# A change to a kernel

A Trainium2 kernel in raw Bass. Each change is traced through the code before it is run; then its result is given, and at the end why.

## The inputs

From the reference program:

~~~python
D_MODEL = 1024
BATCH = 1
SEQ = 1024
DEPTH = 1
DEC_BATCH = 1
DEC_SEQ = 64
PAST_LEN = 1024
CHUNK = 64
N_PAST_CHUNKS = 8
ATTN_REACH = N_PAST_CHUNKS * CHUNK
BAND = (N_PAST_CHUNKS + 1) * CHUNK
N_HEADS_A = 8
HEAD_DIM_A = 64
D_ATTN = N_HEADS_A * HEAD_DIM_A
REL_CLIP = 256
N_REL = 2 * REL_CLIP + 1
ATTN_SCALE = HEAD_DIM_A ** -0.5
N_HEADS_B = 4
DK_B = 128
DV_B = 128
D_RNN = N_HEADS_B * DK_B
IN_WIDTHS = (D_ATTN, D_ATTN, D_ATTN, D_RNN, D_RNN, D_RNN, D_RNN, D_MODEL, D_MODEL)
D_IN = sum(IN_WIDTHS)
IN_SPLITS = tuple(sum(IN_WIDTHS[:i + 1]) for i in range(len(IN_WIDTHS) - 1))
PEER_HEADS = 8
N_KEYS = 128
N_EXPERTS = N_KEYS * N_KEYS
PEER_HALF = 128
PEER_TOPK = 16
PEER_BLOCK = 128
EPS = 1e-6
kernel_name = 'streaming_hybrid_bandattn_hgrn2_peer'
_drawn_inputs = setup_inputs
def setup_inputs(seed: int = 0) -> dict:
    key = jax.random.key(seed)
    ks = jax.random.split(key, 20)
    def nrm(k, shape, scale):
        return jax.random.normal(k, shape, jnp.float32) * scale
    a_len = min(ATTN_REACH, PAST_LEN)
    return {
        'x_prompt': nrm(ks[0], (BATCH, SEQ, D_MODEL), 1.0),
        'x_sample': nrm(ks[1], (DEC_BATCH, DEC_SEQ, D_MODEL), 1.0),
        'cache_attn_k': nrm(ks[2], (DEPTH, DEC_BATCH, a_len, N_HEADS_A, HEAD_DIM_A), 1.0),
        'cache_attn_v': nrm(ks[3], (DEPTH, DEC_BATCH, a_len, N_HEADS_A, HEAD_DIM_A), 1.0),
        'state_hgrn': nrm(ks[4], (DEPTH, DEC_BATCH, N_HEADS_B, DK_B, DV_B), 0.5),
        'norm_mix': 1.0 + nrm(ks[5], (DEPTH, D_MODEL), 0.05),
        'w_in': nrm(ks[6], (DEPTH, D_MODEL, D_IN), D_MODEL ** -0.5),
        'rel_bias': nrm(ks[7], (DEPTH, N_HEADS_A, N_REL), 0.2),
        'lb_logits': nrm(ks[8], (DEPTH + 1, D_RNN), 0.1),
        'hgrn_norm': 1.0 + nrm(ks[9], (DEPTH, N_HEADS_B, DV_B), 0.05),
        'w_branch_a': nrm(ks[10], (DEPTH, D_ATTN, D_MODEL), D_ATTN ** -0.5),
        'w_branch_b': nrm(ks[11], (DEPTH, D_RNN, D_MODEL), D_RNN ** -0.5),
        'w_out': nrm(ks[12], (DEPTH, D_MODEL, D_MODEL), D_MODEL ** -0.5),
        'norm_ffn': 1.0 + nrm(ks[13], (DEPTH, D_MODEL), 0.05),
        'peer_query': nrm(ks[14], (DEPTH, D_MODEL, PEER_HEADS * 2 * PEER_HALF), D_MODEL ** -0.5),
        'peer_subkeys': nrm(ks[15], (DEPTH, 2, PEER_HEADS, N_KEYS, PEER_HALF), PEER_HALF ** -0.5),
        'peer_u': nrm(ks[16], (DEPTH, N_EXPERTS, D_MODEL), D_MODEL ** -0.5),
        'peer_v': nrm(ks[17], (DEPTH, N_EXPERTS, D_MODEL), PEER_HEADS ** -0.5),
        'norm_final': 1.0 + nrm(ks[18], (D_MODEL,), 0.05),
    }
def setup_inputs(seed=0):
    import zlib
    import numpy as np
    out = dict(_drawn_inputs(seed))
    spreads = {}
    factors = {'rel_bias': 3.104}
    for name, (base, spread) in spreads.items():
        noise = np.random.default_rng([zlib.crc32(name.encode()), seed]).standard_normal(out[name].shape)
        drawn = base * np.exp(spread * noise) if base else spread * noise
        out[name] = jnp.asarray(drawn.astype(out[name].dtype))
    for name, factor in factors.items():
        out[name] = (out[name] * factor).astype(out[name].dtype)
    return out
~~~

## The kernel

This version passes the check below. Parts that the changes do not touch are left out, as marked.

~~~python
from contextlib import ExitStack
import concourse.bass as bass
from concourse import mybir
F32 = mybir.dt.float32
U32 = mybir.dt.uint32
ALU = mybir.AluOpType
ACT = mybir.ActivationFunctionType
AX = mybir.AxisListType.X
P = 128
D = 1024
DK = D // P
SEQ = 1024
DEC = 64
CH = 64
HA = 8
DA = 512
CB = DA // P
HB = 4
EPS = 1e-6
NREL = 513
# ... lines 21 to 29 left out
NL = 6
LEVELS = [32, 16, 8, 4, 2, 1]
SAMPLE = 8
GROUPS = [[(0, 128, 0)], [(1, 128, 0), (2, 128, 128)], [(3, 128, 0), (4, 128, 128)],
          [(5, 128, 0), (6, 128, 128)], [(SAMPLE, 64, 0), (7, 128, 64)]]
NG = len(GROUPS)
NT = sum(len(g) for g in GROUPS)
WG = 256
MOST = max(len(g) for g in GROUPS)
# ... lines 39 to 44 stand in the diff
ALL_ON_PE = "IF"
NONE_ON_PE = "BDEGH"
LEAD = 16
HELD = 11
def width(g):
    return sum(t[1] for t in GROUPS[g])
# ... lines 51 to 60 left out
    return sum(len(t) for t in GROUPS[:g])
def slices(g):
# ... lines 63 to 72 left out
    before = [(s, x) for s, costs in zip("ABCDEFGHI", (a, b, c, d, e, f, gg, h, [4.0])) for x in costs]
# ... lines 74 to 100 left out
def order():
    work = units()
    for stage, _ in slices(0)[0][:slices(0)[1]]:
# ... lines 104 to 107 left out
    for g in range(NG):
# ... lines 109 to 111 left out
        last = m + sum(heads_in(t[0]) for t in GROUPS[g])
# ... lines 113 to 121 left out
        for q, stage, _ in todo[at:]:
# ... lines 123 to 157 left out
def slot_table():
    rows, _ = row_table()
    free_from = rows.index((tops - 1, "u", tops - 1, 0))
    last = {s: -R + s - HELD if s >= HELD else s - 2 * R for s in range(R)}
    uses = [0] * R
    slot, turn, prev = [], [], []
# ... lines 164 to 169 left out
        last[s] = n
# ... lines 171 to 180 left out
    for g, _, it in order():
# ... lines 182 to 188 left out
        for _ in left:
            raise AssertionError("slices are left")
def plan_projections():
    blocks, sets, products, parts = [], [], [], {}
    count = [0, 0]
    def add(g, stage, pair, w, nk, c0, kind, what):
        t = len(sets)
        mine = []
# ... lines 197 to 199 left out
        first = len(products)
# ... lines 201 to 209 left out
    for g in range(NG):
# ... lines 211 to 213 left out
        for i in range(2):
            add(g, "D", 0, "w_in", 8, 3584 + 512 * i, "fm", "gate")
            add(g, "D", 1, "w_a", 4, 512 * i, "fm", "branch")
        add(g, "E", 0, "w_in", 8, 1536, "fm", "f")
        add(g, "E", 1, "w_in", 8, 2560, "fm", "qb")
        add(g, "E", 0, "w_in", 8, 2048, "tm", "i")
        add(g, "E", 1, "w_in", 8, 3072, "tm", "g")
        for i in range(2):
            add(g, "G", 0, "w_in", 8, 4608 + 512 * i, "fm", "gate")
            add(g, "G", 1, "w_b", 4, 512 * i, "fm", "branch")
        for i in range(2):
            add(g, "H", i, "w_out", 8, 512 * i, "tm", "o")
# ... lines 226 to 237 stand in the diff
            last_product[b] = end - 1 if b == mine[-1] else first
    by_stage = {}
    for n, pr in enumerate(products):
        by_stage.setdefault((pr[0], pr[1]), []).append(n)
    set_ends = {}
    for _, _, _, first, end in sets:
        set_ends.setdefault(products[first][:2], []).append(end - 1)
    att = [(g, h, ti) for g in range(NG) for h in range(HA) for ti in range(len(GROUPS[g]))]
# ... lines 246 to 265 left out
    sk_scr = nc.dram_tensor("sk_scr", (P, 16 * P), F32, kind="Internal").ap()
# ... lines 267 to 269 left out
    with ExitStack() as ctx:
        def sb(name, shape, dt=F32):
            return ctx.enter_context(nc.sbuf_tensor(name, shape, dt))
        def sem(name):
            return ctx.enter_context(nc.semaphore(name))
        PS = ctx.enter_context(nc.psum_tensor("PS", [P, 8, 512], F32))
# ... lines 276 to 278 left out
        ident = masks[:, NL, :]
        sel = sb("sel", [P, DEC])
        gain_mix = sb("gain_mix", [P, DK])
        lbl = sb("lbl", [P, 2, HB])
        lb = sb("lb", [P, HB])
        one_lb = sb("one_lb", [P, HB])
# ... lines 285 to 293 left out
        wring = sb("wring", [P, NW, 2048])
        S_tile = sb("S_tile", [P, HB, 2, P])
        S_mid = sb("S_mid", [P, HB, P])
        ss = sb("ss", [P, 8])
# ... lines 298 to 300 left out
        arena = sb("arena", [P, 20 * WG + 7680])
        ring = sb("ring", [P, R, D])
# ... lines 303 to 310 left out
        def cut(ap, *shape):
            names = "abcd"[:len(shape)]
            if len(shape) == 1:
                return ap
            return ap.rearrange(f"p ({' '.join(names)}) -> p {' '.join(names)}", **dict(zip(names, shape)))
        def part(at, *shape):
            n = 1
            for k in shape:
                n *= k
            return cut(arena[:, 20 * WG + at:20 * WG + at + n], *shape)
# ... lines 321 to 340 left out
        E = part(0, NL + 1, HB, P)
# ... lines 342 to 346 left out
        kdT = part(6784, P)
        ob = part(6912, HB, P)
        ssq = part(7424, HB)
        rsq = part(7428, HB)
        elast = part(7432, HB, 2)
        junk = part(7440, P)
        qp = part(0, 2 * PH, WG)
        s1 = part(5120, 2, 2, P)
        def top_buffers(at):
            return (at(0, 2, P), at(256, TOPK, TOPK), at(512, TOPK * TOPK), at(768, 2, TOPK, TOPK),
                    at(1280, 2, TOPK), at(1312, 2, TOPK), at(1344, TOPK), at(1360, 2, TOPK), at(1392, 2, TOPK),
# ... lines 358 to 363 stand in the diff
                n *= k
            return cut(held[:, at:at + n], *shape)
        held_s1 = ring[:, HELD:HELD + 2, :].rearrange("p a b -> p (a b)").rearrange("p (h a b) -> p h a b", h=PH, a=2)
        top_part = top_buffers(lambda at, *shape: part(5888 + at, *shape))
        top_held = top_buffers(in_held)
        def top_of(o):
            return top_held if o < tops else top_part
# ... lines 371 to 385 stand in the diff
            "x_in", "n_sq", "n_ms", "n_rt", "n_rs", "xn_ready", "tr_ready")]
        tr_free = sem("tr_free")
        kc_in, vc_in, kt_tr, kt_cp, kv_out = [sem(n) for n in ("kc_in", "vc_in", "kt_tr", "kt_cp", "kv_out")]
        bias_in = [sem("bias_in0"), sem("bias_in1")]
        at_sc, at_biased, at_max, at_exp, at_pT, at_ptc, at_pv, at_rinv, at_oa = [sem(n) for n in (
            "at_sc", "at_biased", "at_max", "at_exp", "at_pT", "at_ptc", "at_pv", "at_rinv", "at_oa")]
        oT_tr, oT_cp = sem("oT_tr"), sem("oT_cp")
        f_fg, f_ln = sem("f_fg"), sem("f_ln")
        hg_D, hg_E, hg_kq, hg_L, hg_at, hg_red, hg_kdT, hg_kdc, hg_st, hg_S, hg_o, hg_oc, hg_ms, hg_rt, hg_ob, \
            hg_oT, hg_obc, st_out = [sem(n) for n in (
                "hg_D", "hg_E", "hg_kq", "hg_L", "hg_at", "hg_red", "hg_kdT", "hg_kdc", "hg_st", "hg_S", "hg_o",
                "hg_oc", "hg_ms", "hg_rt", "hg_ob", "hg_oT", "hg_obc", "st_out")]
        h_out = sem("h_out")
        skT_in, tk_sc, tk_cp, tk_done, tk_cv, tk_exp = [sem(n) for n in (
            "skT_in", "tk_sc", "tk_cp", "tk_done", "tk_cv", "tk_exp")]
        gain_in, gf_in, rel_mid, gh_in, acc_clear, folded = [sem(n) for n in (
            "gain_in", "gf_in", "rel_mid", "gh_in", "acc_clear", "folded")]
        xt_in = [sem("xt_in0"), sem("xt_in1")]
        xp_made = sem("xp_made")
        row_in = [sem(f"row_in{r}") for r in range(R)]
        dve_used, pe_used = sem("dve_used"), sem("pe_used")
        diag_made, v_added = sem("diag_made"), sem("v_added")
        e_gelu, e_w, e_sq, e_ms, e_rt, e_y, y_out, e_rs = [sem(n) for n in (
# ... lines 409 to 427 left out
        def freed(n):
            _, pair, base, first, _ = sets[products[n][2]]
            return pj_free[pair], base + n - first + 1
# ... lines 431 to 440 left out
        kt_before = {g: sum(len(k_tiles[q]) for q in range(g)) for g in range(NG + 1)}
# ... lines 442 to 444 left out
        def _(sp):
            for ti, (tid, rows, _) in enumerate(GROUPS[0]):
# ... lines 447 to 460 stand in the diff
            sp.wait_ge(kv_out, 32 * 5)
            sp.wait_ge(st_out, 32)
            sp.wait_ge(y_out, 16 * 9)
        @block.gpsimd
        def _(pool):
            pool.memset(ident, 0.0).then_inc(consts, 1)
            pool.wait_ge(consts, 1)
            pool.affine_select(out=ident, in_=ident, compare_op=ALU.not_equal, fill=1.0, base=0,
# ... lines 469 to 476 left out
            pool.wait_ge(relE, 1)
            pool.dma_start(rel_line[:, 0:767], rel[:, 0:767]).then_inc(rel_mid, 16)
            pool.wait_ge(rel_mid, 16)
            pool.dma_start(rel_scr, bass.AP(rel_line.tensor, 127, [[768, HA], [-1, P], [1, WIN]])).then_inc(rel_out, 16)
# ... lines 481 to 503 left out
            for n, (m, kind, q, k) in enumerate(rows_in):
# ... lines 505 to 510 left out
                if PREV[n] is not None:
# ... lines 512 to 514 left out
                pool.indirect_dma_start(
                    ring[:, SLOT[n], :], None, u_tab if kind == "u" else v_tab,
                    bass.IndirectOffsetOnAxis(ap=idx[:, at:at + 1], axis=0)).then_inc(row_in[SLOT[n]], 16)
        @block.tensor
        def _(pe):
            def product(n, j, u, done, act_in):
# ... lines 521 to 529 stand in the diff
                for k in range(4):
                    kk = 4 * j + k
                    if kind == "fm":
                        W = width(g)
                        mm = pe.matmul(place(n, W)[:, u], w[:, k, (2 * i + u) * P:(2 * i + u + 1) * P], act_in[:, kk, 0:W],
                                       start=(kk == 0 and u == 0), stop=(kk == end), skip_group_check=True)
                    else:
                        _, rows, c0 = GROUPS[g][i]
                        mm = pe.matmul(place(n)[0:rows], act_in[:, kk, c0:c0 + rows], w[:, k, :],
                                       start=(kk == 0), stop=(kk == end), skip_group_check=True)
                if done:
                    mm.then_inc(pj_ready, 1)
            def turn_rows(g, s, ti):
                tid, rows, c0 = GROUPS[g][ti]
                pe.wait_ge(xn_ready, norm_no[g, s, ti] + 1)
                for half in range(2):
# ... lines 546 to 548 left out
                    for k in range(4):
                        kk = 4 * half + k
                        mm = pe.transpose(PS[:, m % 4, k * P:k * P + rows], xn[0:rows, ti, kk * P:(kk + 1) * P],
                                          ident[0:rows, 0:rows])
                    mm.then_inc(tr_ready, 1)
            pe.wait_ge(consts, 2)
            def mix(g):
                tiles = GROUPS[g]
                nt = len(tiles)
                W = width(g)
# ... lines 559 to 567 left out
                for n in set_ends[g, "B"][-2:]:
                    pe.wait_ge(*freed(n))
# ... lines 570 to 572 left out
                for i, (src, rows) in enumerate(turns):
                    for c in range(CB):
                        mm = pe.transpose(PS[0:rows, i, c * P:(c + 1) * P], src[:, c, 0:rows], ident[:, :])
                    mm.then_inc(kt_tr, 1)
                if g == SG:
                    pe.wait_ge(kc_in, 16)
                    for t in range(4):
                        i = len(turns) + t
                        if i >= 4:
                            pe.wait_ge(kt_cp, kt + i - 3)
                        for c in range(CB):
# ... lines 584 to 600 stand in the diff
                def keys_of(ti):
                    tid, rows, _ = tiles[ti]
                    if tid == SAMPLE:
# ... lines 604 to 607 left out
                def scores(step):
# ... lines 609 to 618 left out
                    for n, (kk, _, nk) in enumerate(keys_of(ti)):
                        mm = pe.matmul(flat[0:rows, at + n * P:at + n * P + nk], q,
                                       kk[p0:p0 + 64, h // 2, 0:nk], start=True, stop=True)
                    mm.then_inc(at_sc, 1)
                def turn_weights(step):
# ... lines 624 to 629 left out
                    for n, (_, _, nk) in enumerate(keys_of(ti)):
                        mm = pe.transpose(flat[0:nk, turned_at(i, n):turned_at(i, n) + rows],
                                          sc[0:rows, i % 2, n * P:n * P + nk], ident[0:rows, 0:rows])
                    mm.then_inc(at_pT, 1)
                def values(step):
# ... lines 635 to 641 left out
                    for n, (_, vv, nk) in enumerate(kv):
                        mm = pe.matmul(PS[0:rows, 3, 256:320], pt[0:nk, i % 2, n * P:n * P + rows],
                                       vv[0:nk, h * 64:(h + 1) * 64], start=(n == 0), stop=(n == len(kv) - 1))
                    mm.then_inc(at_pv, 1)
# ... lines 646 to 656 left out
                for ti, (tid, rows, c0) in enumerate(tiles):
                    for c in range(CB):
                        mm = pe.transpose(PS[:, 2 + ti, c * P:c * P + rows], T1[0:rows, ti, c * P:(c + 1) * P],
                                          ident[0:rows, 0:rows])
                    mm.then_inc(oT_tr, 1)
                yield
                pe.wait_ge(oT_cp, tile_no[g, nt - 1] + 1)
                for n, j, u, done in parts[g, "D"]:
                    product(n, j, u, done, Q if products[n][4] == "branch" else xnT)
                    yield
                yield
                for n, j, u, done in parts[g, "E"]:
                    product(n, j, u, done, xnT)
                    yield
                yield
# ... lines 672 to 677 stand in the diff
                        pe.wait_ge(state_loaded, 16)
                    yield
                    def turn_keys(h):
# ... lines 681 to 687 left out
                        pe.transpose(PS[0:rows, 3, 0:P], E[:, NL, h, 0:rows], ident[:, :]).then_inc(hg_kdT, 1)
                    def outputs(h):
# ... lines 690 to 697 left out
                        for c in range(nch):
                            mm = pe.matmul(PS[c * CH:(c + 1) * CH, 2, 0:P], ecum[:, h, c * CH:(c + 1) * CH],
                                           s_in if c == 0 else S_mid[:, h, :], start=False, stop=True,
                                           skip_group_check=True)
                        mm.then_inc(hg_o, 1)
                    for h in range(HB):
# ... lines 704 to 719 left out
                        for c in range(nch):
                            mm = pe.matmul(PS[:, 3 - c, P:2 * P], kdT[c * CH:(c + 1) * CH, :],
                                           T1[c * CH:(c + 1) * CH, ti, h * P:(h + 1) * P], start=True, stop=True)
                        mm.then_inc(hg_st, 1)
# ... lines 724 to 731 left out
                    for h in range(HB):
                        mm = pe.transpose(PS[:, 3, h * P:h * P + rows], ob[0:rows, h, :], ident[0:rows, 0:rows])
                    mm.then_inc(hg_oT, 1)
# ... lines 735 to 755 left out
                def key_scores(i):
                    ti, h = turns[i]
                    if ti == 0:
                        need = both * (h // 2 + 1)
                        for n in ends[max(0, need - 2):need]:
                            pe.wait_ge(*freed(n))
# ... lines 762 to 765 left out
                    for r0, hh in ((0, h), (DEC, h + PH // 2)) if tid == SAMPLE else ((0, h),):
                        for p in range(2):
                            mm = pe.matmul(PS[r0:r0 + rows, 2 + o % 2, p * P:(p + 1) * P], qp[:, 2 * hh + p, c0:c0 + rows],
                                           skT[:, (p * PH + hh) * P:(p * PH + hh + 1) * P], start=True, stop=True)
                    mm.then_inc(tk_sc, 1)
# ... lines 771 to 791 left out
            def unit(kind, m, k):
                if kind == "S" and m == stn:
# ... lines 794 to 799 left out
                    for half in range(2):
                        mm = pe.matmul(PS[0:DEC, 6 + half, :], ident[:, DEC:P], acc[:, m % 2, 512 * half:512 * (half + 1)],
                                       start=False, stop=True, skip_group_check=True)
                    mm.then_inc(folded, 1)
# ... lines 804 to 813 left out
                for half in range(2):
                    mm = pe.matmul(PS[0:rows, 6 + half, :], diag[:, seq % ND, 0:rows],
                                   ring[:, SLOT[n], 512 * half:512 * (half + 1)],
                                   start=(seq == pe_of[tn][0]), stop=(seq == pe_of[tn][-1] and tn != stn),
                                   skip_group_check=True)
                mm.then_inc(pe_used, 1)
            interleave(mix, unit)
# ... lines 821 to 833 stand in the diff
            def load_bias(g, h):
                bh = g * HA + h
                if bh >= 2:
                    q = att_no[((bh - 2) // HA, (bh - 2) % HA, len(GROUPS[(bh - 2) // HA]) - 1)]
                    act.wait_ge(at_biased, q + 1)
                for t0, j0 in ((0, 0), (64, 64)):
                    act.dma_start(bias[t0:t0 + 64, bh % 2, j0:j0 + 576], rel_scr[h, t0:t0 + 64, j0:j0 + 576])\
                       .then_inc(bias_in[bh % 2], 16)
            def norm_squares(g):
                for ti, (tid, rows, c0) in enumerate(GROUPS[g]):
                    act.activation(xn[0:rows, ti, :], hx[0:rows, ti, :], ACT.Square,
                                   accum_out=ss[0:rows, ti:ti + 1]).then_inc(n_sq, 1)
            def norm_root(g, s):
                act.wait_ge(n_ms, norm_batch[g, s] + 1)
                act.activation(rstd[:, 0:len(GROUPS[g])], ss[:, 0:len(GROUPS[g])], ACT.Sqrt).then_inc(n_rt, 1)
            def sigmoid_gates(g, s, W):
                for n, _, _, done in parts[g, s]:
                    if done and products[n][4] == "gate":
                        act.wait_ge(pj_ready, n + 1)
# ... lines 853 to 857 left out
            def mix(g):
                tiles = GROUPS[g]
                nt = len(tiles)
                W = width(g)
# ... lines 862 to 864 left out
                if g > 0:
                    load_bias(g, 0)
                    load_bias(g, 1)
                if g == SG:
                    act.dma_start(kc, cache_k[0, 0].rearrange("(t p) h d -> p t (h d)", p=P)).then_inc(kc_in, 16)
# ... lines 870 to 877 stand in the diff
                yield
                norm_root(g, "A")
                yield
                yield
                act.wait_ge(n_rs, g + 1)
                for ti, (tid, rows, c0) in enumerate(tiles):
# ... lines 884 to 889 stand in the diff
                        act.wait_ge(tr_ready, m + 1)
                        for k in range(4):
                            kk = 4 * half + k
                            i = act.activation(xnT[:, kk, c0:c0 + rows], PS[:, m % 4, k * P:k * P + rows], ACT.Copy,
# ... lines 894 to 896 left out
                for n, _, _, done in parts[g, "B"]:
                    if not done:
# ... lines 899 to 904 stand in the diff
                    elif what == "k":
                        c -= 4
                        for tid, rows, c0 in tiles:
                            t0 = tid % KV * P
                            dst = kS[:, c:c + 2, 0:DEC] if tid == SAMPLE else kT[:, c:c + 2, t0:t0 + P]
                            i = act.activation(dst, place(n, W)[:, :, c0:c0 + rows], ACT.Copy)
                    else:
                        tid, rows, _ = tiles[ti]
                        dst = vS if tid == SAMPLE else v[:, tid % KV, :]
                        i = act.activation(dst[0:rows, :], place(n)[0:rows], ACT.Copy)
# ... lines 915 to 917 left out
                for i_, ti in enumerate(k_tiles[g]):
                    tid, rows, _ = tiles[ti]
                    act.wait_ge(kt_tr, kt + i_ + 1)
                    act.activation(T2[0:rows, ti, :], PS[0:rows, i_, :], ACT.Copy).then_inc(kt_cp, 1)
                if g == SG:
                    for t in range(4):
                        i_ = len(k_tiles[g]) + t
                        act.wait_ge(kt_tr, kt + i_ + 1)
                        act.activation(kC[:, :, t * P:(t + 1) * P],
                                       PS[:, i_ % 4, :].rearrange("p (c t) -> p c t", c=CB), ACT.Copy)\
# ... lines 928 to 930 left out
                for ti in k_tiles[g]:
                    tid, rows, _ = tiles[ti]
                    ko = k_sample[0, 0] if tid == SAMPLE else k_prompt[0, 0, (tid - 4) * P:(tid - 3) * P]
                    vo = v_sample[0, 0] if tid == SAMPLE else v_prompt[0, 0, (tid - 4) * P:(tid - 3) * P]
                    act.dma_start(ko.rearrange("t h d -> t (h d)"), T2[0:rows, ti, :]).then_inc(kv_out, 16)
# ... lines 936 to 951 stand in the diff
                    _, h, ti = step
                    rows, w = geometry(g, ti)
# ... lines 954 to 984 left out
                for k in range(n + 3):
                    if 1 <= k <= n:
                        exps(steps[k - 1])
                        _, h, ti = steps[k - 1]
                        if ti == nt - 1 and h + 2 < HA:
                            load_bias(g, h + 2)
# ... lines 991 to 996 left out
                for ti, (tid, rows, c0) in enumerate(tiles):
                    act.wait_ge(oT_tr, tile_no[g, ti] + 1)
# ... lines 999 to 1008 stand in the diff
                    if i_ == 11:
                        act.wait_ge(f_fg, g + 1)
# ... lines 1011 to 1014 left out
                    _, _, _, kind, what, c, ti = products[n]
                    act.wait_ge(pj_ready, n + 1)
                    if what == "f":
                        i = act.activation(Q[:, c - 12:c - 10, 0:W], place(n, W), ACT.Sigmoid)
                    elif what == "qb":
                        i = act.activation(Q2[:, c - 20:c - 18, 0:W], place(n, W), ACT.Silu)
                    elif what == "i":
                        rows = tiles[ti][1]
                        i = act.activation(T1[0:rows, ti, :], place(n)[0:rows], ACT.Copy)
                    else:
                        rows = tiles[ti][1]
                        i = act.activation(T2[0:rows, ti, :], place(n)[0:rows], ACT.Silu)
                    i.then_inc(free_sem(n), 1)
                    yield
# ... lines 1029 to 1034 stand in the diff
                    act.wait_ge(hg_D, ft + 1)
                    view = E[:, :, :, :].rearrange("p l h t -> p (l h) t")[:, :, 0:rows]
                    act.activation(view, view, ACT.Exp)
# ... lines 1038 to 1040 left out
                    def keys_turned(h):
# ... lines 1042 to 1045 left out
                        act.activation(kdT[0:rows, :], PS[0:rows, 3, 0:P], ACT.Copy).then_inc(hg_kdc, 1)
# ... lines 1047 to 1077 left out
                    if ti == nt - 1:
                        if g == 0:
                            act.wait_ge(sk_out, 16)
                        act.dma_start(skT, sk_scr).then_inc(skT_in, 16)
                        load_x(g)
                        act.dma_start(gain_ffn, bass.AP(norm_ffn.tensor, 0, [[0, P], [1, D]])).then_inc(gain_in, 16)
# ... lines 1084 to 1087 left out
                for n in set_ends[g, "H"]:
                    act.wait_ge(*freed(n))
# ... lines 1090 to 1108 left out
                def copy_queries(a, b):
                    for n in qn[2 * a:2 * b]:
                        act.wait_ge(pj_ready, n + 1)
                        c = products[n][5]
                        act.activation(qp[:, c:c + 2, 0:W], place(n, W), ACT.Copy).then_inc(free_sem(n), 1)
# ... lines 1114 to 1154 left out
            def unit(kind, m, k):
# ... lines 1156 to 1172 left out
                elif kind == "F":
# ... lines 1174 to 1179 left out
                    elif step == 1:
                        act.wait_ge(e_sq, tn + 1)
                        act.dma_start(xt[:, s, :], bass.AP(norm_final.tensor, 0, [[0, P], [1, D]])).then_inc(gf_in, 16)
# ... lines 1183 to 1189 left out
        def _(dve):
            chain = [0]
            def link(ins):
                chain[0] += 1
                ins.then_inc(dve_chain, 1)
                dve.wait_ge(dve_chain, chain[0])
# ... lines 1196 to 1200 left out
            def route(o, tn, h):
# ... lines 1202 to 1240 left out
                i = dve.tensor_tensor(eq[r], abf[r].unsqueeze(3).to_broadcast(square),
                                      iota16[r, :].unsqueeze(1).unsqueeze(1).to_broadcast(square), ALU.is_equal)
                yield
                link_top(i)
                link_top(dve.tensor_tensor(eq[r], eq[r], sif[r].unsqueeze(2).to_broadcast(square), ALU.mult))
                link_top(dve.tensor_reduce(i12[r], eq[r], AX, ALU.add))
                at = tn % LISTS * P + h * TOPK
                dve.scalar_tensor_tensor(out=idx[r, at:at + TOPK], in0=i12[r, 0, :], scalar=128.0, in1=i12[r, 1, :],
                                         op0=ALU.mult, op1=ALU.add)
                dve.wait_ge(tk_exp, o + 1)
                link_top(dve.reciprocal(ginv[r], gsum[r]))
                dve.tensor_scalar(gates[r, at:at + TOPK], ge[r], ginv[r], None, ALU.mult).then_inc(tk_done, 1)
                yield
            dve.memset(S_tile[:, :, 0, :], 0.0)
            dve.memset(ss[:, :], 1.0)
            dve.memset(hid[:, :, :], 0.0)
            dve.memset(restart[:, :], 1.0).then_inc(dve_chain, 1)
# ... lines 1258 to 1267 stand in the diff
                nt = len(GROUPS[g])
                dve.wait_ge(n_sq, norm_no[g, s, nt - 1] + 1)
                dve.tensor_scalar(ss[:, 0:nt], ss[:, 0:nt], 1.0 / D, EPS, ALU.mult, ALU.add).then_inc(n_ms, 1)
            def gated(g, stage, W):
                late = []
                def gate(n):
                    c = products[n][5]
                    dve.wait_ge(pj_ready, n + 1)
                    gn = gate_product(g, stage, c)
                    dve.wait_ge(*freed(gn))
# ... lines 1278 to 1280 left out
                    else:
                        dve.tensor_tensor(sg[:, c:c + 2, 0:W], place(n, W), sg[:, c:c + 2, 0:W], ALU.mult)\
                           .then_inc(free_sem(n), 1)
                        dve.wait_ge(*freed(n))
                        dve.tensor_tensor(M[:, c:c + 2, 0:W], M[:, c:c + 2, 0:W], sg[:, c:c + 2, 0:W], ALU.add).then_inc(merged, 1)
# ... lines 1286 to 1293 left out
            def mix(g):
                tiles = GROUPS[g]
                W = width(g)
# ... lines 1297 to 1300 left out
                link(dve.memset(bias[DEC:P, :, 0:DEC], NEG))
# ... lines 1302 to 1305 left out
                dve.reciprocal(rstd[:, 0:nt], rstd[:, 0:nt]).then_inc(n_rs, 1)
                yield
# ... lines 1308 to 1316 stand in the diff
                def bias_max(step):
                    i = att_no[step]
                    _, h, ti = step
                    rows, w = geometry(g, ti)
                    bh = g * HA + h
# ... lines 1322 to 1345 left out
                for k in range(n + 3):
# ... lines 1347 to 1349 left out
                    if k < n:
                        bias_max(steps[k])
# ... lines 1352 to 1357 stand in the diff
                for i_ in range(len(parts[g, "E"])):
                    if 6 <= i_ <= HB + 5:
                        h = i_ - 6
                        dve.wait_ge(*freed(en[h // 2]))
                        i = dve.tensor_scalar(K2[:, h, 0:W], Q[:, h, 0:W], one_lb[:, h:h + 1], lb[:, h:h + 1],
                                              ALU.mult, ALU.add)
                        if h == HB - 1:
                            i.then_inc(f_fg, 1)
                    if i_ == 13:
                        dve.wait_ge(f_ln, g + 1)
                        link(dve.tensor_scalar(K2[:, :, 0:W], K2[:, :, 0:W], -1.0, 1.0, ALU.mult, ALU.add))
# ... lines 1369 to 1371 left out
                for n in set_ends[g, "E"][-2:]:
                    dve.wait_ge(*freed(n))
# ... lines 1374 to 1382 left out
                for ti, (tid, rows, c0) in enumerate(tiles):
# ... lines 1384 to 1398 left out
                    dve.tensor_tensor(E[:, NL, :, 0:rows].rearrange("p h (b s) -> p h b s", s=CH),
                                      c3[:, :, :, CH - 1:CH].to_broadcast([P, HB, nch, CH]), c3,
                                      ALU.subtract).then_inc(hg_D, 1)
# ... lines 1402 to 1447 left out
                    dve.tensor_scalar(ssq[0:rows, :], ssq[0:rows, :], 1.0 / P, EPS, ALU.mult, ALU.add).then_inc(hg_ms, 1)
# ... lines 1449 to 1453 left out
                    dve.tensor_tensor(ob[0:rows].rearrange("p h d -> p (h d)"), ob[0:rows].rearrange("p h d -> p (h d)"),
                                      T2[0:rows, ti, :], ALU.mult).then_inc(hg_ob, 1)
# ... lines 1456 to 1459 left out
                def add_out(n):
                    c, ti = products[n][5:7]
                    rows = tiles[ti][1]
                    dve.wait_ge(pj_ready, n + 1)
                    dve.tensor_tensor(hx[0:rows, ti, c:c + 512], place(n)[0:rows], hx[0:rows, ti, c:c + 512],
                                      ALU.add).then_inc(free_sem(n), 1)
# ... lines 1466 to 1481 left out
                for ti, (tid, rows, c0) in enumerate(tiles):
                    dve.scalar_tensor_tensor(out=xn[0:rows, ti, :], in0=hx[0:rows, ti, :], scalar=rstd[0:rows, ti:ti + 1],
                                             in1=gain_ffn[0:rows, :], op0=ALU.mult, op1=ALU.mult).then_inc(xn_ready, 1)
# ... lines 1485 to 1497 left out
            def unit(kind, m, k):
                if kind == "T":
                    next(routes[m])
                elif kind == "W":
# ... lines 1502 to 1505 left out
                    dve.tensor_tensor(wk[:, m % 2, :], glu[:, m % 2, :], gates[:, at:at + TOPK], ALU.mult).then_inc(e_w, 1)
                elif kind == "R":
# ... lines 1508 to 1520 left out
                    if m >= 2 and k not in ON_PE[m - 2]:
# ... lines 1522 to 1529 left out
                        dve.scalar_tensor_tensor(out=acc[:, s, :], in0=ring[:, SLOT[n], :],
                                                 scalar=wk[:, q % 2, k:k + 1], in1=acc[:, s, :],
                                                 op0=ALU.mult, op1=ALU.add).then_inc(dve_used, 1)
# ... lines 1533 to 1544 left out
                elif kind == "F":
# ... lines 1546 to 1551 left out
                    elif step == 2:
# ... lines 1553 to 1556 left out
                        dve.scalar_tensor_tensor(out=acc[0:rows, s, :], in0=acc[0:rows, s, :], scalar=erstd[0:rows, s:s + 1],
                                                 in1=xt[0:rows, s, :], op0=ALU.mult, op1=ALU.mult).then_inc(e_y, 1)
# ... lines 1559 to 1565 left out
def kernel(**inputs):
# ... lines 1567 to 1572 left out
    for name in _INS:
# ... lines 1574 to 1577 left out
        args.append(nc.dram_tensor(f"in_{name}", a.shape, _mybir.dt.from_np(a.dtype), kind="ExternalInput").ap())
    for i, shape in enumerate(_OUTS):
        args.append(nc.dram_tensor(f"out_{i}", shape, _mybir.dt.float32, kind="ExternalOutput").ap())
# ... lines 1581 to 1584 left out
~~~

## The check

Each version is built for the chip and then run in the instruction-level simulator with its race detector on. The run must end, and the outputs must be finite and agree with the reference within bounds. A version can fail by a data race, a semaphore race, a deadlock, NaN or inf, wrong values, a read of memory that it has not written, or a refusal by the build. The simulator fills memory that was never written with NaN and refuses most reads of bytes that still belong to an earlier tile. The race detector takes semaphore waits and drains, with what follows from them, as order. Queue order serves between TensorE's matmuls and transposes, except in the row-tile case below; on another engine it does not order a compute instruction's write after an earlier compute instruction's read, whatever the distance. It also counts as data races, when nothing orders them, two engines on one PSUM bank and 32-partition quadrant, reads included; two matmuls from different row tiles of one tiling mode into one bank and quadrant; and two Pool instructions in which different Q7 cores both read or both write the same 16 partitions, the cores being counted from each operand's start partition. A wait on an engine's compute instruction covers its earlier compute instructions. Most reads of SBUF or PSUM bytes last written under another tensor's name are refused, padding included.

## Change 1, to the kernel above

~~~diff
--- before.py
+++ after.py
@@ -39,6 +39,7 @@
 SG = [g for g in range(NG) if any(t[0] == SAMPLE for t in GROUPS[g])][0]
 KV = 6
 NW = 3
+NWE = 6
 R = 15
 ND = 6
 LISTS = 3
@@ -226,12 +227,25 @@
         for i in (0, 2, 1, 3) if GROUPS[g][0][0] == SAMPLE else range(4):
             add(g, "I", 0, "w_query", 8, 512 * i, "fm", "query")
     return blocks, sets, products, parts
+def weight_slots(n, early):
+    last, uses = [-1] * NWE, [0] * NWE
+    slot, turn, before = [], [], []
+    for b in range(n):
+        s = min(range(NWE if b < early else NW), key=lambda x: (last[x], x))
+        slot.append(s)
+        turn.append(uses[s])
+        before.append(last[s] if uses[s] else None)
+        uses[s] += 1
+        last[s] = b
+    return slot, turn, before
 def build(nc, x_prompt, x_sample, cache_k, cache_v, state_in, norm_mix, w_in, rel_bias, lb_logits,
           hgrn_norm, w_a, w_b, w_out, norm_ffn, w_query, sub_keys, u_tab, v_tab, norm_final,
           y_prompt, y_sample, k_prompt, v_prompt, state_prompt, k_sample, v_sample, state_sample):
     weights = {"w_in": w_in[0], "w_a": w_a[0], "w_b": w_b[0], "w_out": w_out[0], "w_query": w_query[0]}
     xp, xs = x_prompt[0], x_sample[0]
     blocks, sets, products, parts = plan_projections()
+    early = sum(len(mine) for mine, _, _, first, _ in sets if products[first][0] == 0 and products[first][1] != "I")
+    block_slot, block_turn, block_before = weight_slots(len(blocks), early)
     last_product = {}
     for mine, _, _, first, end in sets:
         for b in mine:
@@ -358,6 +372,11 @@
                     at(1424, TOPK), at(1440, 1), at(1441, 1), at(1442, 1),
                     at(1448, 2, TOPK).bitcast(U32), at(1480, TOPK).bitcast(U32), at(1496, 2, TOPK).bitcast(U32))
         held = ring[:, HELD + 2:HELD + 4, :].rearrange("p a b -> p (a b)")
+        def weight_block(b):
+            n = block_slot[b]
+            if n < NW:
+                return wring[:, n, :].rearrange("p (k n) -> p k n", k=4)
+            return ring[:, 2 * n - 2:2 * n, :].rearrange("p a b -> p (a b)").rearrange("p (k n) -> p k n", k=4)
         def in_held(at, *shape):
             n = 1
             for k in shape:
@@ -371,15 +390,17 @@
         def scores_of(o):
             return held_s1[:, o] if o < tops else s1[:, o % 2]
         rel = arena[0:HA, 12 * WG:12 * WG + 767]
-        sk = cut(arena[:, 0:2048], 16, P)
-        skTs = part(3072, 16, P)
+        rel_raw = arena[0:HA, 16 * WG:16 * WG + NREL]
+        sk = cut(ring[:, 0:2, :].rearrange("p a b -> p (a b)"), 16, P)
+        skTs = cut(ring[:, 2:4, :].rearrange("p a b -> p (a b)"), 16, P)
+        lb_in = sem("lb_in")
         const_in, rel_in, sk_in, relE, rel_out, sk_tr, sk_cp, sk_out, consts, lb_d, lb_a, state_loaded = [
             sem(n) for n in ("const_in", "rel_in", "sk_in", "relE", "rel_out", "sk_tr", "sk_cp", "sk_out",
                              "consts", "lb_d", "lb_a", "state_loaded")]
         dve_chain = sem("dve_chain")
         top_chain = sem("top_chain")
         merged = sem("merged")
-        w_in_sem = [sem(f"w_landed{n}") for n in range(NW)]
+        w_in_sem = [sem(f"w_landed{n}") for n in range(NWE)]
         pj_ready = sem("pj_ready")
         pj_free = [sem("pj_free0"), sem("pj_free1")]
         x_in, n_sq, n_ms, n_rt, n_rs, xn_ready, tr_ready = [sem(n) for n in (
@@ -447,14 +468,14 @@
                 sp.dma_start(hx[0:rows, ti, :], rows_of(xp, xs, tid)).then_inc(x_in, 16)
             def load_weights(b):
                 w, k0, c0 = blocks[b]
-                if b >= NW:
-                    sp.wait_ge(pj_ready, last_product[b - NW] + 1)
-                sp.dma_start(wring[:, b % NW, :].rearrange("p (k n) -> p k n", k=4),
+                if block_before[b] is not None:
+                    sp.wait_ge(pj_ready, last_product[block_before[b]] + 1)
+                sp.dma_start(weight_block(b),
                              weights[w].rearrange("(k p) n -> p k n", p=P)[:, k0:k0 + 4, c0:c0 + 512])\
-                  .then_inc(w_in_sem[b % NW], 16)
+                  .then_inc(w_in_sem[block_slot[b]], 16)
             for b in range(len(blocks)):
                 load_weights(b)
-                if b == NW - 1:
+                if b == NWE - 1:
                     sp.dma_start(sk, sub_keys[0].rearrange("a h k d -> k (a h) d")).then_inc(sk_in, 16)
             sp.wait_ge(hg_S, HB * 9)
             sp.dma_start(state_prompt[0, 0].rearrange("h k v -> k h v"), S_tile[:, :, (tile_ids[-1] + 1) % 2, :]).then_inc(st_out, 16)
@@ -521,9 +542,9 @@
                 g, _, t, kind, _, _, i = products[n]
                 mine, pair, base, first, _ = sets[t]
                 b = mine[j]
-                w = wring[:, b % NW, :].rearrange("p (k n) -> p k n", k=4)
+                w = weight_block(b)
                 if n == first and u == 0:
-                    pe.wait_ge(w_in_sem[b % NW], 16 * (b // NW + 1))
+                    pe.wait_ge(w_in_sem[block_slot[b]], 16 * (block_turn[b] + 1))
                     if j == 0 and base:
                         pe.wait_ge(pj_free[pair], base)
                 end = 4 * len(mine) - 1
@@ -584,17 +605,9 @@
                             mm = pe.transpose(PS[:, i % 4, c * P:(c + 1) * P], kc[:, t, c * P:(c + 1) * P],
                                               ident[:, :])
                         mm.then_inc(kt_tr, 1)
-                if g == 0:
-                    pe.wait_ge(sk_in, 16)
-                    for b in range(4):
-                        for k in range(4):
-                            mm = pe.transpose(PS[:, b, k * P:(k + 1) * P], sk[:, 4 * b + k, :], ident[:, :])
-                        mm.then_inc(sk_tr, 1)
                 yield
                 if k_tiles[g]:
                     pe.wait_ge(kt_cp, kt + len(k_tiles[g]) + (4 if g == SG else 0))
-                if g == 0:
-                    pe.wait_ge(sk_cp, 4)
                 if g == SG:
                     pe.wait_ge(vc_in, 16)
                 steps = [s for s in att if s[0] == g]
@@ -672,6 +685,15 @@
                 for ti, (tid, rows, c0) in enumerate(tiles):
                     ft = tile_no[g, ti]
                     nch = rows // CH
+                    if g == 0:
+                        for n in set_ends[g, "E"][-2:]:
+                            pe.wait_ge(*freed(n))
+                        pe.wait_ge(sk_in, 16)
+                        for b in range(4):
+                            for k in range(4):
+                                mm = pe.transpose(PS[:, b, k * P:(k + 1) * P], sk[:, 4 * b + k, :], ident[:, :])
+                            mm.then_inc(sk_tr, 1)
+                        pe.wait_ge(sk_cp, 4)
                     for _ in range(4):
                         yield
                     if tid == SAMPLE:
@@ -821,13 +843,10 @@
         @block.scalar
         def _(act):
             with nc.allow_non_contiguous_dma(reason="small vectors laid over partitions"):
+                act.dma_start(rel_raw, rel_bias[0]).then_inc(rel_in, 16)
                 act.dma_start(gain_mix[:, :], norm_mix[0].rearrange("(k p) -> p k", p=P)).then_inc(const_in, 16)
-                act.dma_start(lbl[:, :, :], lb_logits.rearrange("a (h p) -> p a h", p=P)).then_inc(const_in, 16)
-                act.dma_start(rel[:, 383:767], bass.AP(rel_bias.tensor, NREL - 1, [[NREL, HA], [-1, 384]]))\
-                   .then_inc(rel_in, 16)
+                act.dma_start(lbl[:, :, :], lb_logits.rearrange("a (h p) -> p a h", p=P)).then_inc(lb_in, 16)
             act.wait_ge(consts, 2)
-            act.wait_ge(lb_d, 1)
-            act.activation(lb[:, :], lbl[:, 0, :], ACT.Sigmoid).then_inc(lb_a, 1)
             def load_x(g):
                 for ti, (tid, rows, _) in enumerate(GROUPS[g]):
                     act.dma_start(hx[0:rows, ti, :], rows_of(xp, xs, tid)).then_inc(x_in, 16)
@@ -870,8 +889,6 @@
                     act.dma_start(vC, cache_v[0, 0].rearrange("(t p) h d -> p t (h d)", p=P)).then_inc(vc_in, 16)
                     act.dma_start(S_tile[:, :, s_slot, :], state_in[0, 0].rearrange("h k v -> k h v"))\
                        .then_inc(state_loaded, 16)
-                if g == 0:
-                    act.wait_ge(const_in, 32)
                 act.wait_ge(x_in, x_tiles[g, "A"])
                 norm_squares(g)
                 yield
@@ -884,6 +901,8 @@
                     act.activation(xn[0:rows, ti, :], hx[0:rows, ti, :], ACT.Copy, scale=rstd[0:rows, ti:ti + 1])\
                        .then_inc(xn_ready, 1)
                 yield
+                if g == 0:
+                    act.wait_ge(const_in, 16)
                 for ti, (tid, rows, c0) in enumerate(tiles):
                     for half in range(2):
                         m = n_tr(g, "A", ti) + half
@@ -899,6 +918,10 @@
                         yield
                         continue
                     _, _, _, kind, what, c, ti = products[n]
+                    if g == 0 and what == "v":
+                        act.wait_ge(rel_out, 16)
+                        load_bias(g, 0)
+                        load_bias(g, 1)
                     act.wait_ge(pj_ready, n + 1)
                     if what == "q":
                         i = act.activation(Q[:, c:c + 2, 0:W], place(n, W), ACT.Copy)
@@ -936,16 +959,6 @@
                     vt = vS[0:rows, :] if tid == SAMPLE else v[:, tid % KV, :]
                     act.dma_start(vo.rearrange("t h d -> t (h d)"), vt).then_inc(kv_out, 16)
                 act.dma_start(gain_hgrn, bass.AP(hgrn_norm.tensor, 0, [[0, P], [1, DA]])).then_inc(gh_in, 16)
-                if g == 0:
-                    act.wait_ge(rel_out, 16)
-                    load_bias(g, 0)
-                    load_bias(g, 1)
-                    for b in range(4):
-                        act.wait_ge(sk_tr, b + 1)
-                        act.activation(skTs[:, 4 * b:4 * b + 4, :], PS[:, b, :].rearrange("p (a b) -> p a b", a=4),
-                                       ACT.Copy).then_inc(sk_cp, 1)
-                    act.wait_ge(sk_cp, 4)
-                    act.dma_start(sk_scr, skTs.rearrange("p a b -> p (a b)")).then_inc(sk_out, 16)
                 yield
                 def exps(step):
                     i = att_no[step]
@@ -999,10 +1012,11 @@
                     act.activation(Q[:, :, c0:c0 + rows],
                                    PS[:, 2 + ti, :].rearrange("p (c t) -> p c t", c=CB)[:, :, 0:rows], ACT.Copy)\
                        .then_inc(oT_cp, 1)
+                if g == 0:
+                    act.wait_ge(lb_d, 1)
+                    act.activation(lb[:, :], lbl[:, 0, :], ACT.Sigmoid).then_inc(lb_a, 1)
                 yield
                 yield from sigmoid_gates(g, "D", W)
-                if g == 0:
-                    act.wait_ge(sk_out, 16)
                 if any(k_tiles[q] for q in range(g + 1)):
                     act.wait_ge(kv_out, 32 * sum(len(k_tiles[q]) for q in range(g + 1)))
                 for i_, (n, _, _, done) in enumerate(parts[g, "E"]):
@@ -1029,6 +1043,13 @@
                 yield
                 for ti, (tid, rows, c0) in enumerate(tiles):
                     ft = tile_no[g, ti]
+                    if g == 0:
+                        for b in range(4):
+                            act.wait_ge(sk_tr, b + 1)
+                            act.activation(skTs[:, 4 * b:4 * b + 4, :], PS[:, b, :].rearrange("p (a b) -> p a b", a=4),
+                                           ACT.Copy).then_inc(sk_cp, 1)
+                        act.wait_ge(sk_cp, 4)
+                        act.dma_start(sk_scr, skTs.rearrange("p a b -> p (a b)")).then_inc(sk_out, 16)
                     yield
                     yield
                     yield
@@ -1258,10 +1279,9 @@
             chain[0] += 1
             dve.wait_ge(dve_chain, chain[0])
             link(dve.memset(restart[:, :].rearrange("p (c t) -> p c t", t=CH)[:, :, 0:1], 0.0))
-            dve.wait_ge(const_in, 32)
-            dve.tensor_tensor(lbl[:, 0, :], lbl[:, 0, :], lbl[:, 1, :], ALU.subtract).then_inc(lb_d, 1)
-            dve.wait_ge(lb_a, 1)
-            link(dve.tensor_scalar(one_lb[:, :], lb[:, :], -1.0, 1.0, ALU.mult, ALU.add))
+            dve.wait_ge(rel_in, 16)
+            dve.tensor_copy(rel[:, 383:767], rel_raw[:, NREL - 1:NREL - 385:-1])
+            dve.tensor_copy(rel[:, 0:383], rel_raw[:, NREL - 1:NREL].to_broadcast([HA, 383])).then_inc(relE, 1)
             dve.wait_ge(consts, 2)
             link(dve.tensor_tensor(sel[:, :], ident[:, 0:DEC], ident[:, DEC:P], ALU.add))
             def norm_mean(g, s):
@@ -1308,9 +1328,6 @@
                 yield
                 for ti in range(nt):
                     yield
-                if g == 0:
-                    dve.wait_ge(rel_in, 16)
-                    dve.tensor_copy(rel[:, 0:383], rel[:, 383:384].to_broadcast([HA, 383])).then_inc(relE, 1)
                 for _ in range(16 + 2 * nt):
                     yield
                 yield
@@ -1352,6 +1369,11 @@
                     yield
                 if g == SG:
                     dve.wait_ge(kv_out, 32 * sum(len(k_tiles[q]) for q in range(g + 1)))
+                if g == 0:
+                    dve.wait_ge(lb_in, 16)
+                    dve.tensor_tensor(lbl[:, 0, :], lbl[:, 0, :], lbl[:, 1, :], ALU.subtract).then_inc(lb_d, 1)
+                    dve.wait_ge(lb_a, 1)
+                    link(dve.tensor_scalar(one_lb[:, :], lb[:, :], -1.0, 1.0, ALU.mult, ALU.add))
                 yield
                 yield from gated(g, "D", W)
                 en = by_stage[g, "E"]
~~~

### Trace

1. Hunks in order.
   - `NWE = 6` is added.
   - `weight_slots`, `early` and the block lists choose weight slots.
   - `weight_block` maps slots 3 to 5 onto `ring`.
   - `rel_raw` is arena 16*WG onward; `sk` and `skTs` move to `ring[:, 0:2]` and `ring[:, 2:4]`; `lb_in` and three weight semaphores are added.
   - SP loads and PE products use the new tables; `sk` loads after block 5.
   - The 16 PE transposes of `sk` (banks 0-3) and the ACT copies move from the end of B to the start of F.
   - `rel_bias` is loaded forward and reversed on VectorE.
   - `lb`/`one_lb` move after attention; `const_in` is waited at 16 before the xnT copies.
   - Group 0's bias loads move before the "v" product; the E-stage `sk_out` wait goes.

2. Weight slots. Group 0's printed D to H sets give 6 + 8 + 6 + 4 = 24 blocks. Q, k and v in B, 8 k-tiles each, would add 6, so `early` = 30 on that count (the B adds are left out).
   - Trips 0 to 5 give slots 0 to 5, turn 0, before None.
   - Trip 6 gives slot 0, turn 1, before 0; trip 29 gives slot 5, turn 4.
   - Trips 30, 31, 32 pick among three slots whose last are 24, 25, 26: slots 0, 1, 2, turn 5. Trip 33 gives slot 0, before 30.
   
   A different `early` changes only the numbers, since `last`, `uses` and `before` are kept per slot.

3. Can a load overwrite a block in use, or can two loads share a semaphore in flight? SP waits `pj_ready >= last_product[block_before[b]] + 1`, the last reader's mark for that very slot. That reader had waited for `16 * (block_turn[block_before[b]] + 1)`. One transfer per slot semaphore is outstanding, and the full 16 is awaited, as the Trainium skill's DMA page requires. `before` is at most `b - 3` and a set has at most two blocks, so no wait points forward. Closed.

4. Ring overlap. Slot 3 is `ring[:, 4:6]`, slot 4 is 6:8 and slot 5 is 8:10. `sk` is 0:2 and `skTs` 2:4. The held score and top-k buffers start at row 11. None overlap. Each view has 2048 elements, split as 4 x 512 or 16 x 128.

5. Can a gather hit ring rows while PE still reads early weights? First-use gathers have no PREV wait. Their `idx` comes from `route`, closed by `tk_done`, which depends on `tk_sc` from PE. Group 0's `tk_sc` follows every D, E, G and H matmul on PE's queue, and a wait on a PE matmul covers earlier ones. Pool's own wait line is left out, but reading `idx` needs it. The same chain covers PE's reads of `sk`. Later groups use only slots below `NW`. Closed.

6. The outgoing DMA reads `skTs`, in rows 2 and 3. ACT waits `sk_out` at 16 before `act.dma_start(skT, sk_scr)`, and the key scores consume `skT` after `skT_in`. Gathers follow the scores, so the read is finished. The removed E wait guarded the old arena address, which this data no longer occupies.

7. Transposes in F. Which bank readers could remain? PE waits `freed` on the last two sets of E, pairs 0 and 1. These counts are cumulative, so D and E reads through both pairs are done. The attention output copies were covered by PE's `oT_cp` wait. PE then waits `sk_in`, writes banks 0 to 3 and increments `sk_tr` four times. ACT waits 1, 2, 3, 4, copies and increments `sk_cp`; PE waits 4 before the HGRN work. No bank is shared at one time. ACT reaches this after its E copies, and PE needs from ACT only those; `sk_in` comes from a load that SP issues after block 5, before any `pj_ready` wait, so no cycle. Group 0 has one tile, so the block runs once. The yield counts stay unchanged.

8. Relative bias. `rel_raw[:, NREL - 1:NREL - 385:-1]` is 512 down to 129: 384 elements, filling 383..766. The old descriptor began at `NREL - 1` with `[-1, 384]`: same values. Columns 0..382 take element 512, as before. The two inputs and outputs lie at 3072..3838 and 4096..4608, disjoint. Both are fp32 SBUF copies, and the Trainium skill's VectorE pages allow step -1. How slicing builds a negative step is not printed beyond NumPy-like indexing; some risk remains.

9. Who orders the copies? DVE waits `rel_in` at 16, the first instruction ACT issues. `relE` on the second copy covers the first. Pool waits `relE`, then stages through `rel_mid` to `rel_out`.
   - Could something else overwrite 16*WG before DVE reads it? The arena map is left out. The old `rel` at 12*WG already had to survive stage A. An 8-block activation tile starting there would have collided with it, so the space up to 20*WG looks like later-stage buffers.
   - From the "v" product on, ACT has waited `rel_out`, and attention on DVE needs the loaded bias. Both are behind the reads. The exact names cannot be checked.

10. Bias loading. Does "v" occur twice? Group 0 has one tile, and the branch is passed only for `done` products, so one token-major product gives one pair of loads. ACT waits `rel_out` before reading `rel_scr`. Load order per `bias_in` is the same. The DMA writes rows 64:128 from column 64, while the printed DVE memset writes rows 64:128, columns 0:64: disjoint. The `rel_out` wait depends on ACT's own first load, DVE setup and Pool only, so it cannot wait on ACT's later work.

11. `lb`. DVE, after its attention loop, waits `lb_in` 16, subtracts, increments `lb_d` and waits `lb_a`. ACT reaches its `lb_d` wait after the `oT_tr` wait and the `oT_cp` copy. PE's transposes need the attention outputs, and DVE's part in those comes before DVE stops. ACT therefore arrives, and the pair resolves. The first read of `one_lb` is the K2 scaling in E, after the linked write, and `lb` is read only after `lb_a`.

12. `const_in` now counts one DMA, and ACT waits 16 before the copies that use the gain. Norm squares, the root and the xn copies do not read the gain. The other printed `const_in` waits, both at 32, are removed, so none is stranded among printed lines.

13. Weighing. No fault follows from the printed lines. The riskiest access is early weights living in gather slots; it closes through `tk_sc` behind PE's earlier matmuls, with `tk_done` ahead of `idx`. Remaining doubts are the unseen arena occupant at 16*WG and the negative slice. The forecast is that the check passes.

Verdict before the run: it passes the check (chance of passing: 85 in 100).

### Result

The version failed with a data race.

~~~text
RaceCondition: Single-core race (core 0)
WRITE(ss) without proper synchronization with prior op WRITE(ss) which is DVE instruction #2, but this WRITE is only synchronized with DVE instructions through #0.
Prior Instruction I-21771 : DVE Memset out=[dt.float32@ss_set:[[8, 128], [1, 8]]] mode=Const constant=1065353216 
Current Instruction I-17928 : ACT Activation wait:S[x_in]>=16 out=[dt.float32@arena_set+9216:[[12800, 128], [1, 1024]], dt.float32@ss_set:[[8, 128], [1, 1]]] in=[dt.float32@arena_set+7168:[[12800, 128], [1, 1024]], 0, 1, 0] func=ActivationFunctionType.Square  update:S[n_sq]++1
~~~

## Why change 1 failed

Another version passed the same check. Against the failing version:

~~~diff
--- before.py
+++ after.py
@@ -393,7 +393,7 @@
         rel_raw = arena[0:HA, 16 * WG:16 * WG + NREL]
         sk = cut(ring[:, 0:2, :].rearrange("p a b -> p (a b)"), 16, P)
         skTs = cut(ring[:, 2:4, :].rearrange("p a b -> p (a b)"), 16, P)
-        lb_in = sem("lb_in")
+        lb_in, ss_set = sem("lb_in"), sem("ss_set")
         const_in, rel_in, sk_in, relE, rel_out, sk_tr, sk_cp, sk_out, consts, lb_d, lb_a, state_loaded = [
             sem(n) for n in ("const_in", "rel_in", "sk_in", "relE", "rel_out", "sk_tr", "sk_cp", "sk_out",
                              "consts", "lb_d", "lb_a", "state_loaded")]
@@ -889,6 +889,8 @@
                     act.dma_start(vC, cache_v[0, 0].rearrange("(t p) h d -> p t (h d)", p=P)).then_inc(vc_in, 16)
                     act.dma_start(S_tile[:, :, s_slot, :], state_in[0, 0].rearrange("h k v -> k h v"))\
                        .then_inc(state_loaded, 16)
+                if g == 0:
+                    act.wait_ge(ss_set, 1)
                 act.wait_ge(x_in, x_tiles[g, "A"])
                 norm_squares(g)
                 yield
@@ -1273,7 +1275,7 @@
                 dve.tensor_scalar(gates[r, at:at + TOPK], ge[r], ginv[r], None, ALU.mult).then_inc(tk_done, 1)
                 yield
             dve.memset(S_tile[:, :, 0, :], 0.0)
-            dve.memset(ss[:, :], 1.0)
+            dve.memset(ss[:, :], 1.0).then_inc(ss_set, 1)
             dve.memset(hid[:, :, :], 0.0)
             dve.memset(restart[:, :], 1.0).then_inc(dve_chain, 1)
             chain[0] += 1
~~~

The fault is an unordered pair of writes to `ss`. VectorE runs `dve.memset(ss[:, :], 1.0)`. ScalarE's `norm_squares(0)` then writes `accum_out=ss[0:rows, ti:ti + 1]`.

In the kernel before change 1, ACT's prologue held `act.wait_ge(lb_d, 1)`. `lb_d` was incremented by the `lbl` subtraction, which VectorE issued after its memsets. By the check's rule, a wait on an engine's compute instruction covers its earlier compute instructions, so that wait also ordered the `ss` memset.

Change 1 moved the wait and the subtraction behind group 0's attention. Before `norm_squares(0)`, ACT's printed waits are now `consts`, incremented by Pool, and `x_in`, incremented by DMA. Neither covers a VectorE instruction. This fits the message: ordered "through #0", while the memset is #2.

The repair attaches `.then_inc(ss_set, 1)` to the memset and puts `act.wait_ge(ss_set, 1)` before `norm_squares(g)` for group 0. The increment sits on the writer itself and the wait precedes the first ACT write, so the race is cured, not hidden.

The Trainium skill's architecture overview says the engines run independently unless a semaphore orders them. On a chip, a late memset would replace a sum of squares with 1.0 and spoil the normalisation. How often the timing would allow that is not run.

The trace in hindsight. Step 11 went wrong. It followed the moved `act.wait_ge(lb_d, 1)` only for the bytes of `lb` and `one_lb`. It assumed without checking that the wait's old place ordered nothing else.

The diff prints its removal just after `act.wait_ge(consts, 2)`. The VectorE stream prints `dve.memset(ss[:, :], 1.0)` ahead of the old `lb_d` increment, and `norm_squares` prints its accumulator output into `ss`. Listing ACT's waits before that call would have left only Pool and DMA semaphores.

Step 12 came closest. It noted that norm squares do not read the gain, which is true. It did not ask what they write, or who wrote those bytes earlier. Step 1 recorded only that `lb`/`one_lb` move, so the lost wait never became an item of its own.

Step 13 ranked the ring slots and the negative slice as the main risks; the repaired version keeps both and passes. The block counts and turns in step 2 recount correctly.

To carry over. When a wait is moved later or removed, list every earlier instruction of the engine it waited on, and check that the waits left still order each of those reads and writes before the waiting engine's first access that conflicts with it, including accumulator outputs.
